# A change to a kernel

A Trainium2 kernel in Tile. Each change is traced through the code before it is run; then its result is given, and at the end why.

## The inputs

From the reference program:

~~~python
D_MODEL = 2048
BATCH = 1
SEQ = 256
DEPTH = 1
CTX_LEN = 256
GRID_W = 64
MIX_W = 2 * D_MODEL
SSD_W = MIX_W // 2
SSD_HEADS = 32
SSD_HEAD_DIM = SSD_W // SSD_HEADS
SSD_GROUPS = 8
SSD_STATE = 128
SSD_CHUNK = 128
CONV_W = 5
MLP_W = MIX_W - SSD_W
MLP_GROUPS = 16
MLP_GROUP_DIM = MLP_W // MLP_GROUPS
MLP_CHUNK = 128
GN = SSD_GROUPS * SSD_STATE
XBC_W = SSD_W + 2 * GN
DT_W = 2 * SSD_HEADS
IN_W = XBC_W + DT_W + SSD_W + 3 * MLP_W
EPS = 1e-6
kernel_name = "hybrid_ssd_chunkmlp_prefix_dit"
_drawn_inputs = setup_inputs
def setup_inputs(seed: int = 0) -> dict:
    key = jax.random.key(seed)
    ks = jax.random.split(key, 20)
    D = D_MODEL
    nrm = jax.random.normal
    x = nrm(ks[0], (BATCH, SEQ, D), jnp.float32)
    c = nrm(ks[1], (BATCH, D), jnp.float32)
    ctx = nrm(ks[2], (BATCH, CTX_LEN, D), jnp.float32)
    c_ctx = nrm(ks[3], (D,), jnp.float32)
    w_ada = nrm(ks[4], (DEPTH, D, 3 * D), jnp.float32) * (0.5 * D ** -0.5)
    b_ada = 0.01 * nrm(ks[5], (DEPTH, 3 * D), jnp.float32)
    g_pre = 1.0 + 0.05 * nrm(ks[6], (DEPTH, D), jnp.float32)
    g_post = 1.0 + 0.05 * nrm(ks[7], (DEPTH, D), jnp.float32)
    w_in = nrm(ks[8], (DEPTH, D, IN_W), jnp.float32) * D ** -0.5
    conv_w = nrm(ks[9], (DEPTH, CONV_W, XBC_W), jnp.float32) * CONV_W ** -0.5
    conv_b = 0.01 * nrm(ks[10], (DEPTH, XBC_W), jnp.float32)
    u_dt = jax.random.uniform(ks[11], (DEPTH, 2, SSD_HEADS), jnp.float32)
    dt0 = jnp.exp(u_dt * (np.log(0.1) - np.log(0.001)) + np.log(0.001))
    dt_bias = dt0 + jnp.log(-jnp.expm1(-dt0))
    a_log = jnp.log(jax.random.uniform(ks[12], (DEPTH, 2, SSD_HEADS), jnp.float32, 1.0, 16.0))
    d_skip = 1.0 + 0.1 * nrm(ks[13], (DEPTH, SSD_HEADS), jnp.float32)
    g_ssd = 1.0 + 0.05 * nrm(ks[14], (DEPTH, SSD_W), jnp.float32)
    g_v = 1.0 + 0.05 * nrm(ks[15], (DEPTH, MLP_W), jnp.float32)
    w_s = nrm(ks[16], (DEPTH, MLP_GROUPS, MLP_CHUNK, MLP_CHUNK), jnp.float32) * (0.5 * MLP_CHUNK ** -0.5)
    b_s = 1.0 + 0.05 * nrm(ks[17], (DEPTH, MLP_GROUPS, MLP_CHUNK), jnp.float32)
    g_mlp = 1.0 + 0.05 * nrm(ks[18], (DEPTH, MLP_W), jnp.float32)
    w_out = nrm(ks[19], (DEPTH, MIX_W, D), jnp.float32) * MIX_W ** -0.5
    return {"x": x, "c": c, "ctx": ctx, "c_ctx": c_ctx, "w_ada": w_ada, "b_ada": b_ada,
            "g_pre": g_pre, "g_post": g_post, "w_in": w_in, "conv_w": conv_w, "conv_b": conv_b,
            "dt_bias": dt_bias, "a_log": a_log, "d_skip": d_skip, "g_ssd": g_ssd, "g_v": g_v,
            "w_s": w_s, "b_s": b_s, "g_mlp": g_mlp, "w_out": w_out}
def setup_inputs(seed=0):
    import zlib
    import numpy as np
    out = dict(_drawn_inputs(seed))
    spreads = {}
    factors = {'ctx': 5.583,
     'c_ctx': 5.269,
     'b_ada': 4.933,
     'g_post': 3.74,
     'conv_b': 8.0,
     'd_skip': 5.914,
     'g_ssd': 5.385,
     'g_v': 8.0,
     'b_s': 6.198,
     'g_mlp': 5.461}
    for name, (base, spread) in spreads.items():
        noise = np.random.default_rng([zlib.crc32(name.encode()), seed]).standard_normal(out[name].shape)
        drawn = base * np.exp(spread * noise) if base else spread * noise
        out[name] = __import__('jax').numpy.asarray(drawn.astype(out[name].dtype))
    for name, factor in factors.items():
        out[name] = (out[name] * factor).astype(out[name].dtype)
    return out
~~~

## The kernel

This version passes the check below. Parts that the changes do not touch are left out, as marked.

~~~python
from contextlib import ExitStack
import concourse.bass as bass
import concourse.tile as tile
from concourse import mybir
from concourse.masks import make_identity
from concourse._compat import with_exitstack
F32 = mybir.dt.float32
F32R = mybir.dt.float32r
BF16 = mybir.dt.bfloat16
AF = mybir.ActivationFunctionType
ALU = mybir.AluOpType
PSUM = bass.MemoryType.PSUM
P = 128
D = 2048
KT = D // P
TOK = 512
EPS = 1e-6
NGRP = 8
FIRST = (0, 1, 2, 3, 12, 13, 15)
REST = tuple(i for i in range(32) if i not in FIRST)
NST = len(FIRST)
WST = 64 + NST * P
WH = 64 + 3 * P
NSING = 4
KD = 12
XROW = ((3, 4, 5), (6, 7, 8), (9, 10), (11, 12), (13,), (14, 15))
LAST = (-1, 4, 5, 0, 1, 2, 3, 6)
WSSD = (0, 1, 2, 3, 4, 12, 5, 6, 13, 7, 8, 14, 9, 10, 15, 11)
C_BADA, C_GPRE, C_GSSD, C_GMLP, C_BS, C_CW, C_CB, NPC = 0, 48, 64, 80, 96, 112, 272, 304
def _tile_order():
    order = []
    for g in range(NGRP):
        order += [2 * g, 2 * g + 1, 16 + g, 24 + g]
    return order
@with_exitstack
def tile_hybrid_ssd_mlp(
    ctx: ExitStack,
    tc: tile.TileContext,
    xch: bass.AP,
    xtok: bass.AP,
    ccols: bass.AP,
    crow: bass.AP,
    wada: bass.AP,
    pcols: bass.AP,
# ... lines 45 to 54 left out
):
    nc = tc.nc
    ORDER = _tile_order()
    def mkpool(**kw):
        return tc.tile_pool(reuse_waits="tile", **kw)
    cpool = ctx.enter_context(mkpool(name="cpool", bufs=1))
    hpool = ctx.enter_context(mkpool(name="hpool", bufs=1))
    wp = {}
    def load_raw(src, name):
        raw = wp["raw"].tile([P, 2048], F32, tag="raw", name=name)
        nc.sync.dma_start(raw, src)
        return raw
    def split(raw, n, name):
        hi = wp["spl"].tile([P, n], F32R, tag="hi", name=f"hi_{name}")
        lo = wp["spl"].tile([P, n], F32R, tag="lo", name=f"lo_{name}")
        nc.scalar.copy(hi, raw)
        nc.vector.tensor_tensor(lo, raw, hi.bitcast(F32), op=ALU.subtract)
        return hi, lo
    ypad = ctx.enter_context(mkpool(name="ypad", bufs=1, side="right"))
    ypad.tile([P, 120], F32, name="ypad")
    ypool = ctx.enter_context(mkpool(name="ypool", bufs=1, side="right"))
    y = ypool.tile([P, 2, D], F32, tag="big16", name="y")
    st = ExitStack()
    stx = st.enter_context(mkpool(name="stx", bufs=1, side="right"))
    wp["spl"] = st.enter_context(mkpool(name="spl0", bufs=3, side="right"))
    st2 = st.enter_context(mkpool(name="st2", bufs=2, side="right"))
    st3 = st.enter_context(mkpool(name="st3", bufs=3, side="right"))
    stp = st.enter_context(mkpool(name="stp", bufs=1, side="right"))
    wp["raw"] = st.enter_context(mkpool(name="raw0", bufs=6, side="right"))
    pc = cpool.tile([P, NPC], F32, name="pc")
    nc.scalar.dma_start(pc, pcols)
    dtc = stp.tile([P, 64], F32, name="dtc")
    ident = cpool.tile([P, P], F32, name="ident")
    make_identity(nc, ident)
    ones = cpool.tile([P, P], F32, name="ones")
    nc.vector.memset(ones, 1.0)
    def tri(pool, name, sgn, strict):
        t = pool.tile([P, P], F32, name=name)
        nc.gpsimd.memset(t, 1.0)
        nc.gpsimd.affine_select(
            out=t, in_=t, pattern=[[sgn, P]], compare_op=ALU.is_gt if strict else ALU.is_ge,
            fill=0.0, base=0, channel_multiplier=-sgn,
        )
        return t
    tri_le = tri(cpool, "tri_le", 1, False)
    tri_ge = tri(cpool, "tri_ge", -1, False)
    tri_lt = tri(cpool, "tri_lt", 1, True)
    tri_gt = tri(cpool, "tri_gt", -1, True)
    dsk = cpool.tile([P, 32], F32, name="dsk")
    hab = stp.tile([P, KT, 2, 2], F32, name="hab")
    bab = stp.tile([P, KT, 2], F32, name="bab")
    nc.vector.tensor_scalar(bab[:, :, 0], pc[:, C_BADA + 16 : C_BADA + 32], 1.0, None, op0=ALU.add)
    nc.vector.tensor_copy(bab[:, :, 1], pc[:, C_BADA : C_BADA + 16])
    gate = cpool.tile([P, 48], F32, name="gate")
    nc.gpsimd.memset(gate, 0.0)
    cpool.tile([P, 64], F32, name="cpad")
    hhi = [hpool.tile([P, TOK], F32R, name=f"hhi{k}") for k in range(KT)]
    hlo = [hpool.tile([P, TOK], F32R, name=f"hlo{k}") for k in range(KT)]
    def mm3(ps, whi, wlo, k, start, stop, lat_only=False):
        s = slice(256, 512) if lat_only else slice(0, 512)
        nc.tensor.matmul(ps, lhsT=whi, rhs=hhi[k][:, s], start=start, stop=False)
        nc.tensor.matmul(ps, lhsT=whi, rhs=hlo[k][:, s], start=False, stop=False)
        nc.tensor.matmul(ps, lhsT=wlo, rhs=hhi[k][:, s], start=False, stop=stop)
    def bc(ap, axis, n):
        u = ap.unsqueeze(axis)
        shp = list(u.shape)
        shp[axis] = n
        return u.to_broadcast(shp)
    def yseg(j):
        return y[:, j // 4, (j % 4) * 512 : (j % 4 + 1) * 512]
    zq = (yseg(2), yseg(3), yseg(7)[:, 0:256])
    zdt = yseg(1)
    slot = (1, 2, 0, 3)
    zt, e = yseg(5)[:, 0:256], yseg(5)[:, 256:512]
    s1, pl = yseg(6)[:, 0:256], yseg(6)[:, 256:512]
    s2 = yseg(4)[:, 0:256]
    at = y[:, 0, 256:512].rearrange("p (t h) -> p t h", t=4)
    fold = yseg(7)[:, 256:320]
    A = yseg(7)[:, 320:384]
    nc.vector.tensor_reduce(fold, ident.rearrange("p (g m) -> p m g", g=2), axis=mybir.AxisListType.X, op=ALU.add)
    acp = ctx.enter_context(mkpool(name="acp", bufs=2, space=PSUM))
    sps = ctx.enter_context(mkpool(name="sps", bufs=6, space=PSUM))
    def spt(shape, name):
        return sps.tile(shape, F32, tag="s", name=name)
    xT = stx.tile([P, KT, TOK], F32, name="xT")
    epsc = stp.tile([P, 1], F32, name="epsc")
    nc.vector.memset(epsc, EPS)
    sc = stp.tile([P, KT, 32], F32, name="sc")
    nc.vector.memset(sc, 0.0)
    sc2 = stp.tile([P, KT, 2], F32, name="sc2")
    nc.sync.dma_start(sc2, ccols)
    crw = wp["raw"].tile([P, 2048], F32, tag="raw", name="crw")[0:1, 0:1024].rearrange("o (v k) -> o v k", v=2)
    nc.sync.dma_start(crw, crow[:, KD * P :].unsqueeze(0))
    cb, cbj = (yseg(2), yseg(3)), yseg(0)
    part = {}
    sel = stp.tile([P, 4, 32], F32, name="sel")
    nc.vector.tensor_reduce(sel[:, 0], ident.rearrange("p (g m) -> p m g", g=4), axis=mybir.AxisListType.X, op=ALU.add)
    nc.vector.tensor_copy(sel[:, 1:4], bc(sel[:, 0], 1, 3))
    ada_raw = {}
    UNITS = [(kt,) for kt in range(NSING)] + [(m, m + 1) for m in range(NSING, KT, 2)]
    def ada_place(ci):
        if ci < 2 * NSING:
            return ci // 2, 64, 8 * (ci % 2), 8
        return (ci - 2 * NSING) // 4 + NSING, 128, 4 * (ci % 4 - 1), 4
    def ada_load(*cs):
        for ci in cs:
            ada_raw[ci] = load_raw(wada[ci], f"ada_{ci}")
    ada_ps = {}
    def ada_rows(c):
        u, k0 = c // 2, 8 * (c % 2)
        if k0 == 0:
            ada_ps[u] = spt([P, 512], f"psada{u}")
        ps = ada_ps[u]
        raw = ada_raw.pop(c)
        for kk in range(8):
            g = kk % 4
            nc.tensor.matmul(ps[32 * g : 32 * g + 32, 0:256], lhsT=sc[:, k0 + kk, :], rhs=raw[:, kk * 256 : (kk + 1) * 256],
                             start=k0 == 0 and kk < 4, stop=k0 > 0 and kk >= 4)
    def ada_keep(u):
        cp = st2.tile([P, 256], F32, tag="cp", name=f"adac{u}")
        nc.vector.tensor_copy(cp, ada_ps[u][:, 0:256])
        ada_ps[u] = cp, ada_ps[u][:, 256:260]
    def ada_sum(u):
        cp, pt = ada_ps[u]
        for q in range(2):
            nc.tensor.matmul(pt[:, 2 * q : 2 * q + 2], lhsT=cp[:, q * P : (q + 1) * P], rhs=sel[:, 0, 0:2],
                             start=True, stop=True)
    def ada_one(u):
        pt = ada_ps.pop(u)[1]
        for q in range(2):
            nc.scalar.activation(hab[:, u, q, :], pt[:, 2 * q : 2 * q + 2], AF.Identity, bias=bab[:, u, q : q + 1])
    def ada_mm(ci):
        u, n, k0, nk = ada_place(ci)
        if k0 == 0:
            ada_ps[u] = spt([P, 512], f"psada{u}")
        ps = ada_ps[u]
        raw = ada_raw.pop(ci)
        for kk in range(nk):
            k = k0 + kk
            for g in range(4):
                o = (kk * 4 + g) * n
                nc.tensor.matmul(ps[32 * g : 32 * g + 32, 0:n], lhsT=sc[:, k, :], rhs=raw[:, o : o + n],
                                 start=k == 0, stop=k == (KT if u < NSING else KD) - 1)
    def ada_part(u, i):
        q, v = divmod(i, 2)
        if i == 0:
            part[u] = ada_raw.pop(4 * u - 2 * NSING), st2.tile([P, 4, 2], F32, tag="part", name=f"part{u}")
        raw, acc = part[u]
        nc.vector.scalar_tensor_tensor(cbj, raw[:, q * 512 : (q + 1) * 512], 1.0, cb[v], op0=ALU.mult, op1=ALU.mult,
                                       accum_out=acc[:, q, v : v + 1])
    def ada_bias(u):
        acc = part[u][1]
        m = UNITS[u][0]
        nc.vector.tensor_tensor(acc, acc, bc(bab[:, m : m + 2].rearrange("p k q -> p (k q)"), 2, 2), op=ALU.add)
    def ada_fin(u):
        ps = ada_ps.pop(u)
        n = 64 * len(UNITS[u])
        tr = st2.tile([P, 128], F32, tag="row", name=f"adat{u}")
        nc.vector.transpose(tr[:, 0:n], ps[:, 0:n])
        m = UNITS[u][0]
        b = part.pop(u)[1] if u in part else bc(bab[:, m], 2, 2)
        nc.vector.tensor_tensor(hab[:, m : m + n // 64].rearrange("p k q v -> p (k q) v"),
                                tr[:, 0:n].rearrange("p (q r) -> p q r", r=32)[:, :, 0:2], b, op=ALU.add)
    ET = mybir.EngineType
# ... lines 219 to 221 left out
    def wst_load(kt):
        w = st3.tile([P, WST], F32, tag="wst", name=f"wst{kt}")
        nc.sync.dma_start(w, wst[kt])
        wraw[kt] = w
    for t in range(4):
        nc.sync.dma_start(xT[:, 4 * t : 4 * t + 4, :].rearrange("p k t -> p (k t)"), xch[t])
    ada_load(0)
    def ada_load2(c):
        ada_raw[c] = raw = wp["raw"].tile([P, 2048], F32, tag="raw", name=f"ada_{c}")
        for hf in range(2):
            nc.sync.dma_start(raw[:, hf * 1024 : (hf + 1) * 1024], wada[c][:, hf * 1024 : (hf + 1) * 1024])
    ada_load2(1)
    wraw[0] = st3.tile([P, WST], F32, tag="wst", name="wst0")
    for a, b in ((0, WH), (WH, WST)):
        nc.sync.dma_start(wraw[0][:, a:b], wst[0][:, a:b])
    ada_load(2)
    ada_load2(3)
    wst_load(1)
    ada_load(4, 5)
    nc.scalar.activation(sc[:, :, 0:2], sc2, AF.Silu)
    nc.scalar.activation(crw, crw, AF.Silu)
    nc.scalar.activation(sc2[:, 0, 0:1], epsc, AF.Sqrt)
    psw = spt([P, 512], "psw")
    def warm(*ns):
        for n in ns:
            nc.tensor.matmul(psw[:, 0:n], lhsT=ones, rhs=ones[:, 0:1].to_broadcast([P, n]), start=True, stop=True)
    warm(512, 512, 512)
    for v in range(2):
        pcv = acp.tile([P, 512], F32, tag="acc", name=f"pscb{v}")
        nc.tensor.matmul(pcv, lhsT=ones[0:1, :], rhs=crw[:, v], start=True, stop=True)
        nc.scalar.copy(cb[v], pcv)
    pss = spt([P, TOK], "pss")
    for k in range(KT):
        sq = yseg((1, 6, 0, 4, 5)[k % 5])
        if k % 2:
            nc.vector.tensor_tensor(sq, xT[:, k, :], xT[:, k, :], op=ALU.mult)
        else:
            nc.scalar.activation(sq, xT[:, k, :], AF.Square)
        g = k % 4
        nc.tensor.matmul(pss[32 * g : 32 * g + 32, :], lhsT=ones[:, 0:32], rhs=sq, start=k < 4, stop=k >= KT - 4)
        if g == 3:
            warm(512)
            if k < 12:
                warm(256)
    rb, ss4 = yseg(4), yseg(5)
    nc.vector.transpose(ss4, pss)
    psb = spt([P, KT], "psb")
    nc.tensor.matmul(psb, lhsT=sel.rearrange("p g m -> p (g m)"), rhs=ss4.rearrange("p (b i) -> p b i", i=32)[:, :, 0],
                     start=True, stop=True)
    rc = stp.tile([P, KT], F32, name="rc")
    nc.scalar.activation(rc, psb, AF.Sqrt, bias=epsc, scale=1.0 / D)
    nc.vector.reciprocal(rc, rc)
    nc.vector.tensor_copy(ss4.rearrange("p (b i) -> p b i", i=32), bc(rc, 2, 32))
    nc.vector.transpose(rb, ss4)
    ada_mm(0)
    ada_mm(1)
    warm(512, 512)
    psdt = spt([P, TOK], "psdt")
    psx = []
    for i in range(6):
        psx.append(spt([P, 512], f"psx{i}") if i < 4 else acp.tile([P, 512], F32, tag="acc", name=f"psx{i}"))
    psx.append(psx[3][:, 256:512])
    psx[3] = psx[3][:, 0:256]
    sp0 = {}
    def split_hi(kt, a=0, b=WST):
        if a == 0:
            sp0[kt] = (wp["spl"].tile([P, WST + 64], F32R, tag="hi", name=f"hi_st{kt}"),
                       wp["spl"].tile([P, WST - 64], F32R, tag="lo", name=f"lo_st{kt}"))
        nc.scalar.copy(sp0[kt][0][:, 64 + a : 64 + b], wraw[kt][:, a:b])
    def split_dt(kt):
        hi = sp0[kt][0]
        nc.vector.tensor_tensor(hi[:, 0:64], wraw[kt][:, 0:64], hi[:, 64:P].bitcast(F32), op=ALU.subtract)
    def split_lo(kt, a=64, b=WST):
        hi, lo = sp0[kt]
        nc.vector.tensor_tensor(lo[:, a - 64 : b - 64], wraw[kt][:, a:b], hi[:, 64 + a : 64 + b].bitcast(F32), op=ALU.subtract)
    def scale_x(kt):
        nc.vector.scalar_tensor_tensor(xT[:, kt, :], xT[:, kt, :], pc[:, C_GPRE + kt : C_GPRE + kt + 1], rb,
                                       op0=ALU.mult, op1=ALU.mult)
    def make_h(kt):
        sl = (slice(256, 512), slice(0, 256))
        for t in (hhi[kt], xT[:, kt, :]):
            for v, s in enumerate(sl):
                nc.scalar.activation(t[:, s], xT[:, kt, s], AF.Identity, bias=hab[:, kt, 1, v : v + 1],
                                     scale=hab[:, kt, 0, v : v + 1])
    def make_hl(kt):
        nc.vector.tensor_tensor(hlo[kt], xT[:, kt, :], hhi[kt].bitcast(F32), op=ALU.subtract)
    def dt_tok():
        nc.scalar.copy(zdt, psdt)
        ps = spt([P, 4, 64], "pstok")
        for t in range(4):
            nc.tensor.matmul(ps[:, slot[t], :], lhsT=zdt[:, t * P : (t + 1) * P], rhs=fold, start=True, stop=True)
        nc.vector.tensor_tensor(zt.rearrange("p (t h) -> p t h", t=4), ps, bc(dtc, 1, 4), op=ALU.add)
    def row_steps(kt):
        m = [("m", i) for i in range(-1, NST)]
        if kt == KT - 1:
            out_ = [("m", i) for i in LAST]
            out_.insert(3, ("t", 0))
            for i in range(2):
                out_.insert(out_.index(("m", 4 + i)) + 1, ("z", i))
            return out_
        n = kt + 1
        c_, d_, l_, h_, e_ = [(w, n) for w in ("c", "d", "l", "h", "e")]
        m0 = [("m", -1), ("p", 0), ("p", 1), ("p", 2), ("w", 0), ("q", 0), ("q", 1), ("q", 2)]
        m1 = [("m", i) for i in range(3, NST)]
        u = (n - NSING) // 2 + NSING
        x = [("x", k) for k in XROW[kt]] if kt < len(XROW) else []
        p = 4 * u - 2 * NSING
        if n < NSING:
            r = [("r", 2 * n), ("r", 2 * n + 1)]
            q = 8 if n == 1 else 6
            v = [("v", (NSING, i)) for i in range(4)] if n == NSING - 1 else []
            return (m0[:q] + r + [c_, ("k", n), d_, ("l1", n)] + m1[:1] + [("g", n), ("o", n), h_, ("l2", n)] + x[:1]
                    + [e_] + x[1:] + v + m0[q:] + m1[1:])
        if kt % 2 == 0:
            v = [("v", (u + 1, i)) for i in range(4)] if n + 1 < KT else []
            return [e_, c_, d_, l_] + v + x + m0 + m1
        v = [("v", (u, i)) for i in range(4, 8)] + [("b", u)]
        a = [("a", c) for c in range(p + 1, p + 4)]
        t = v + [("f", u), h_, d_, l_, e_] + x + [("h", n + 1)]
        if n == NSING:
            return m0[:5] + a[:2] + m0[5:] + m1[:1] + a[2:] + [c_] + t + m1[1:]
        return a[:1] + m0 + a[1:] + [c_] + t + m1
    STEPS = {"a": ada_mm, "f": ada_fin, "v": lambda ui: ada_part(*ui), "b": ada_bias, "r": ada_rows, "x": scale_x, "e": make_hl, "k": ada_keep, "g": ada_sum, "o": ada_one,
             "h": make_h, "c": split_hi, "d": split_dt, "l": split_lo,
             "l1": lambda n: split_lo(n, 64, WH), "l2": lambda n: split_lo(n, WH)}
    def dt_mm(kt, low):
        nc.tensor.matmul(psdt, lhsT=sp0[kt][0][:, 0:P], rhs=(hhi, hlo)[low][kt], start=kt == 0 and not low,
                         stop=kt == KT - 1 and bool(low))
    def step(kt, what, i):
        if what in STEPS:
            STEPS[what](i)
# ... lines 353 to 385 left out
    for kt in range(KT):
        cs = (2 * kt + 6, 2 * kt + 7) if kt + 3 < KT else ()
        if kt < NSING - 2:
            wst_load(kt + 2)
        ada_load(*cs)
        if NSING - 2 <= kt < KT - 2:
            wst_load(kt + 2)
        if kt == 5:
            nc.sync.dma_start(dtc, dtp[0:1].partition_broadcast(P))
            nc.sync.dma_start(A, dtp[1:2].partition_broadcast(P))
            nc.sync.dma_start(dsk, dskip.partition_broadcast(P))
        for what, i in row_steps(kt):
            step(kt, what, i)
    st.close()
    wp["raw"] = ctx.enter_context(mkpool(name="rawp", bufs=4))
    wp["spl"] = ctx.enter_context(mkpool(name="splp", bufs=4))
    cvs = ExitStack()
    drp = ctx.enter_context(mkpool(name="drp", bufs=1, space=bass.MemoryType.DRAM))
# ... lines 404 to 412 left out
    def load_to(n):
        while pos[0] < min(n, len(stream)):
            raws[pos[0]] = load_raw(stream[pos[0]], f"w{pos[0]}")
            pos[0] += 1
    def raw_half(u):
        load_to(u // 2 + 3)
        return raws[u // 2][:, (u % 2) * 1024 : (u % 2 + 1) * 1024]
    def split_hi(u):
        raw = raw_half(u)
        hi = wp["spl"].tile([P, 1024], F32R, tag="hi", name=f"hi_w{u}")
        nc.scalar.copy(hi, raw)
        halves[u] = (hi, None)
    def split_lo(u):
        hi = halves[u][0]
        lo = wp["spl"].tile([P, 1024], F32R, tag="lo", name=f"lo_w{u}")
        nc.vector.tensor_tensor(lo, raw_half(u), hi.bitcast(F32), op=ALU.subtract)
        halves[u] = (hi, lo)
    def split_to(n):
        while pos[1] < min(n, 2 * len(stream)):
            u = pos[1]
            raw = raw_half(u)
            if u in hold:
                for q in range(2):
                    rq, t = raw[:, q * 512 : (q + 1) * 512], hold[u] + q
                    nc.scalar.copy(hhi[t], rq)
                    nc.vector.tensor_tensor(hlo[t], rq, hhi[t].bitcast(F32), op=ALU.subtract)
            else:
                halves[u] = split(raw, 1024, f"w{u}")
            pos[1] += 1
    def half(u):
        if pos[1]:
            split_to(u + 4)
        else:
            later(0.1, lambda: split_hi(u + 3))
            later(1.4, lambda: split_lo(u + 3))
        return halves.pop(u)
    queue = []
    now = [0.0]
    seq = [0]
    def later(dt, fn):
        queue.append((now[0] + dt, seq[0], fn))
        seq[0] += 1
    def pump(dt=0.0, flush=False):
        now[0] += dt
        while True:
            due = [q for q in queue if flush or q[0] <= now[0]]
            if not due:
                return
            q = min(due)
            queue.remove(q)
            q[2]()
    done = {}
    def conv_tile(i, src, d0, ds):
# ... lines 466 to 470 left out
        T = {}
        def tap0():
            if ch < 16:
                o = cv3.tile([P, n], F32, tag="xs", name=f"xbc{i}")
            else:
                o = cv2.tile([P, n], F32, tag="cs" if lat else "bs", name=f"xbc{i}")
            nc.scalar.activation(o, src, AF.Identity, bias=pc[:, C_CB + i : C_CB + i + 1], scale=cw[:, 2:3])
            T["o"] = o
# ... lines 479 to 492 left out
        def silu():
            nc.scalar.activation(T["o"], T["o"], AF.Silu)
            done[i] = T["o"]
        later(d0, tap0)
        later(d0 + 0.9, taps)
        later(d0 + ds, silu)
    dtt = cv1.tile([P, 4, 64], F32, name="dtt")
    ed = cv1.tile([P, 384], F32, name="ed")
    acol = yseg(7)[:, 384:512].rearrange("p (a h) -> p a h", a=4)
    arow = yseg(6)[0:32].rearrange("p (a q) -> p a q", a=4)
    acs = drp.tile([32, 4 * P], F32, name="acs")
    eu = ed.rearrange("p (u h) -> p u h", h=32)
    def wctx(t, d):
        return eu[:, 4 + t if d == 0 else t]
    def wlt(d):
        return eu[:, 3 - d]
    eac = ed[:, 192:320].rearrange("p (c d h) -> p c d h", c=2, d=2)
    eat = ed[:, 320:384].rearrange("p (d h) -> p d h", d=2)
    def dt_all():
# ... lines 512 to 527 left out
        nc.vector.scalar_tensor_tensor(dtt.rearrange("p t h -> p (t h)"), zt, 0.0, pl, op0=ALU.max, op1=ALU.add)
        nc.vector.scalar_tensor_tensor(at, dtt, -1.0, bc(A, 1, 4), op0=ALU.mult, op1=ALU.mult)
        split_lo(2)
    def dt_decay():
# ... lines 532 to 534 left out
        terms = [
            (tri_lt, slice(0, 3), slice(3, 8, 2)),
            (tri_gt, slice(3, 6), slice(0, 5, 2)),
            (ones, slice(1, 5, 3), slice(3, 5)),
            (tri_le, slice(6, 9, 2), slice(0, 7, 6)),
            (tri_ge, slice(7, 10, 2), slice(1, 8, 6)),
            (ones, slice(10, 12), slice(0, 8, 7)),
        ]
        for n, (m, dst, src) in enumerate(terms):
            nc.tensor.matmul(pu[:, dst, :], lhsT=m, rhs=a8[:, src, :], start=n == 0, stop=n == len(terms) - 1)
        nc.scalar.activation(ed, psd, AF.Exp)
    def dt_weights():
        d8 = dtt.rearrange("p t (d h) -> p (t d) h", d=2)
        nc.vector.tensor_tensor(eu[:, 0:3], eu[:, 0:3], d8[:, 3:8:2], op=ALU.mult)
        nc.vector.tensor_tensor(eu[:, 3:6], eu[:, 3:6], d8[:, 0:5:2], op=ALU.mult)
    def dt_rows():
        psa = spt([32, 4, P], "psa")
        for d in range(2):
            for c in range(2):
                nc.tensor.matmul(psa[:, d * 2 + c, :], lhsT=at[:, 3 * c, d * 32 : (d + 1) * 32],
                                 rhs=tri_le if d == 0 else tri_ge, start=True, stop=True)
        nc.scalar.copy(arow, psa)
    def dt_out():
        nc.gpsimd.dma_start(acs, arow.rearrange("h a q -> h (a q)"))
        row_load(0)
    def dt_cols():
        pst = spt([P, 4, 32], "pst")
        for a in range(4):
            nc.tensor.transpose(pst[:, a, :], arow[:, a, :], ident[0:32, 0:32])
        nc.scalar.mul(acol, pst, -1.0)
    rows_ = {}
    def row_load(g):
        if g >= NGRP:
            return
        R = cv1.tile([P, 4, 2, 2, P], F32, tag="R", name=f"R{g}")
        nc.gpsimd.dma_start(R.rearrange("p h d c q -> p (h d c q)"),
                            acs[4 * g : 4 * g + 4, :].rearrange("h x -> (h x)").unsqueeze(0).partition_broadcast(P))
        rows_[g] = R
    gs_ = {}
    def hp(ap):
        return ap.rearrange("p (h q) -> p h q", h=4)
    def ssd_x(g, xi):
        S = gs_.setdefault(g, {})
        if xi == 0:
            S["xk"] = cv2.tile([P, 4, 256], F32, tag="xk", name=f"xk{g}")
        xk = S["xk"]
        xt = done.pop(4 * g + xi)
        p = spt([P, 4, P], f"ptx{g}{xi}")
        for t in range(4):
            nc.tensor.transpose(p[:, t, :], xt[:, t * P : (t + 1) * P], ident)
        S["ptx", xi] = p
    def ssd_xc(g, xi):
        nc.scalar.copy(gs_[g]["xk"][:, :, xi * P : (xi + 1) * P], gs_[g]["ptx", xi])
    def ssd_w(g):
        S = gs_[g]
        xk, h4 = S["xk"], slice(4 * g, 4 * g + 4)
        xw = cv1.tile([P, 2, 2, 256], F32, tag="xw", name=f"xw{g}")
        for t in range(2):
            for d in range(2):
                nc.gpsimd.tensor_tensor(hp(xw[:, t, d, :]), hp(xk[:, t, :]), bc(wctx(t, d)[:, h4], 2, 64), op=ALU.mult)
        xl = cv1.tile([P, 2, 256], F32, tag="xl", name=f"xl{g}")
        for d in range(2):
            nc.gpsimd.tensor_tensor(hp(xl[:, d, :]), hp(xk[:, 2 + d, :]), bc(wlt(d)[:, h4], 2, 64), op=ALU.mult)
        S["xw"], S["xl"] = xw, xl
    def ssd_b(g):
        bt = done[4 * g + 2]
        bk = cv1.tile([P, 4, P], F32, tag="bk", name=f"bk{g}")
        p = spt([P, 4, P], f"ptb{g}")
        for t in range(4):
            nc.tensor.transpose(p[:, t, :], bt[:, t * P : (t + 1) * P], ident)
        S = gs_.setdefault(g, {})
        S["bk"], S["ptb"] = bk, p
    def ssd_bc(g):
        nc.scalar.copy(gs_[g]["bk"], gs_[g]["ptb"])
    def ssd_d(g, c, h2):
        R = rows_[g]
        for h in (h2, h2 + 1):
            for d in range(2):
                nc.scalar.activation(R[:, h, d, c, :], R[:, h, d, c, :], AF.Identity,
                                     bias=acol[:, 2 * d + c, 4 * g + h : 4 * g + h + 1])
    def ssd_min(g, c):
        R = rows_[g]
        if c == 0:
            gs_.setdefault(g, {})["E"] = cv1.tile([P, 2, 4, P], F32, tag="E", name=f"E{g}")
        nc.vector.tensor_tensor(gs_[g]["E"][:, c], R[:, :, 0, c, :], R[:, :, 1, c, :], op=ALU.min)
        if c == 1:
            row_load(g + 1)
    def ssd_e(g):
        E = gs_[g]["E"]
        nc.scalar.activation(E, E, AF.Exp)
    def plan_d(d0, g, step):
        if g < NGRP:
            for n in range(4):
                later(d0 + n * step, lambda n=n: ssd_d(g, n // 2, 2 * (n % 2)))
    def plan_e(d0, g):
        if g < NGRP:
            later(d0, lambda: ssd_min(g, 0))
            later(d0 + 0.7, lambda: ssd_min(g, 1))
            later(d0 + 2, lambda: ssd_e(g))
    def ssd_cb(g):
        S = gs_[g]
        bt, ct = done[4 * g + 2], done[4 * g + 3]
        pcb = spt([P, 2, P], f"pcb{g}")
        for c in range(2):
            nc.tensor.matmul(pcb[:, c, :], lhsT=bt[:, 256 + c * P : 384 + c * P], rhs=ct[:, c * P : (c + 1) * P],
                             start=True, stop=True)
        S["pcb"] = pcb
    def ssd_cbm(g):
        S = gs_[g]
        cbf = cv1.tile([P, 2, P], F32, tag="cbf", name=f"cbf{g}")
        cbb = cv1.tile([P, 2, P], F32, tag="cbb", name=f"cbb{g}")
        nc.vector.tensor_tensor(cbb, S["pcb"], bc(tri_ge, 1, 2), op=ALU.mult)
        nc.vector.tensor_tensor(cbf, S["pcb"], bc(tri_le, 1, 2), op=ALU.mult)
        S["cbf"], S["cbb"] = cbf, cbb
    def ssd_states(g):
        S = gs_[g]
        bk, xw, xl = S["bk"], S["xw"], S["xl"]
        psc = spt([P, 2, 256], f"psc{g}")
        for t in range(2):
            nc.tensor.matmul(psc, lhsT=bk[:, t, :], rhs=xw[:, t], start=t == 0, stop=t == 1)
        psl = spt([P, 2, 256], f"psl{g}")
        for d in range(2):
            nc.tensor.matmul(psl[:, d, :], lhsT=bk[:, 2 + d, :], rhs=xl[:, d, :], start=True, stop=True)
        S["psc"], S["psl"] = psc, psl
    def ssd_hc(g):
        S = gs_[g]
        S["hs"] = cv1.tile([P, 2, 2, 256], F32, tag="hs", name=f"hs{g}")
        nc.scalar.copy(S["hs"].rearrange("p c d x -> p (c d) x")[:, 0:4:3, :], S["psc"])
    def ssd_hd(g):
        hs, h4 = gs_[g]["hs"], slice(4 * g, 4 * g + 4)
        for d in range(2):
            c = 1 - d
            nc.gpsimd.tensor_tensor(hp(hs[:, c, d, :]), hp(hs[:, 1 - c, d, :]), bc(eat[:, d, h4], 2, 64), op=ALU.mult)
    def ssd_hl(g):
        S = gs_[g]
        for d in range(2):
            hd = S["hs"][:, 1 - d, d, :]
            nc.vector.tensor_tensor(hd, S["psl"][:, d, :], hd, op=ALU.add)
    def ssd_mb(g, c):
        S = gs_[g]
        M = cv1.tile([P, 4, P], F32, tag="M", name=f"M{g}{c}")
        nc.gpsimd.tensor_tensor(M, bc(S["cbb"][:, c, :], 1, 4),
                                bc(dtt[:, 3 * c, 32 + 4 * g : 36 + 4 * g], 2, P), op=ALU.mult)
        S["M"] = M
    def ssd_m(g, c):
        S = gs_[g]
        E, M = S["E"], S["M"]
        for h in range(4):
            nc.vector.scalar_tensor_tensor(M[:, h, :], S["cbf"][:, c, :], dtt[:, 3 * c, 4 * g + h : 4 * g + h + 1],
                                           M[:, h, :], op0=ALU.mult, op1=ALU.add)
        nc.vector.tensor_tensor(E[:, c], M, E[:, c], op=ALU.mult)
    def yg(g, c):
        return y[:, c, g * 256 : (g + 1) * 256]
    def ssd_sk(g):
        for c in range(2):
            nc.gpsimd.tensor_tensor(hp(yg(g, c)), hp(gs_[g]["xk"][:, 2 + c, :]), bc(dsk[:, 4 * g : 4 * g + 4], 2, 64),
                                    op=ALU.mult)
    def ssd_o(g):
        S = gs_[g]
        ct, hs = done[4 * g + 3], S["hs"]
        S["pso"] = [spt([P, 2, 256], f"pso{g}{c}") for c in range(2)]
        for c in range(2):
            nc.tensor.matmul(S["pso"][c], lhsT=ct[:, c * P : (c + 1) * P], rhs=hs[:, c], start=True, stop=True)
    def ssd_yo(g, c):
        S = gs_[g]
        h4 = slice(4 * g, 4 * g + 4)
        yo = cv1.tile([P, 2, 256], F32, tag=f"yo{c}", name=f"yo{g}{c}")
        nc.vector.tensor_tensor(yo.rearrange("p d (h q) -> p d h q", h=4),
                                S["pso"][c].rearrange("p d (h q) -> p d h q", h=4),
                                bc(eac[:, c, :, h4], 3, 64), op=ALU.mult)
        S["yo", c] = yo
    def ssd_ya(g, c):
        yo = gs_[g]["yo", c]
        for d in range(2):
            nc.gpsimd.tensor_tensor(yg(g, c), yg(g, c), yo[:, d, :], op=ALU.add)
    def ssd_yd(g):
        S = gs_[g]
        E, xk = S["E"], S["xk"]
        ps = spt([P, 2, 2, P], f"psy{g}")
        for c in range(2):
            for q in range(2):
                for hh in range(2):
                    h = 2 * q + hh
                    nc.tensor.matmul(ps[64 * hh : 64 * hh + 64, c, q, :], lhsT=xk[:, 2 + c, h * 64 : (h + 1) * 64],
                                     rhs=E[:, c, h, :], start=True, stop=True)
        S["psy"] = ps
    def ssd_yc(g):
        S = gs_[g]
        S["yc"] = cv1.tile([P, 2, 2, P], F32, tag="M", name=f"yc{g}")
        nc.scalar.copy(S["yc"], S["psy"])
    def ssd_yt(g):
        S = gs_[g]
        S["pty"] = spt([P, 2, 2, P], f"pty{g}")
        for c in range(2):
            for q in range(2):
                nc.tensor.transpose(S["pty"][:, c, q, :], S["yc"][:, c, q, :], ident)
    def ssd_yf(g):
        ya = y[:, :, g * 256 : (g + 1) * 256]
        nc.vector.tensor_tensor(ya, ya, gs_[g]["pty"].rearrange("p c q k -> p c (q k)"), op=ALU.add)
# ... lines 734 to 761 left out
    later(9.2, dt_cols)
    later(2.5, lambda: nc.scalar.copy(zq[2], psx[6]))
    plan_tile(0, psx[0], 5, ds=7.5, tx=9.5)
    plan_tile(1, psx[1], 12.5, ds=8.5, tx=12.3)
# ... lines 766 to 771 left out
    for n, i in enumerate(REST):
        lat = ORDER[i] >= 24
        ps = acp.tile([P, 256 if lat else 512], F32, tag="acc", name=f"psx{i}")
# ... lines 775 to 788 left out
    ssq = cpool.tile([P, 3, 2, 4], F32, name="ssq")
    rr = cpool.tile([P, 3, 2], F32, name="rr")
    def rms(i):
        nc.vector.tensor_reduce(rr[:, i, :], ssq[:, i], axis=mybir.AxisListType.X, op=ALU.add)
        nc.vector.tensor_scalar(rr[:, i, :], rr[:, i, :], 1.0 / D, EPS, op0=ALU.mult, op1=ALU.add)
        nc.scalar.activation(rr[:, i, :], rr[:, i, :], AF.Sqrt)
        nc.vector.reciprocal(rr[:, i, :], rr[:, i, :])
    lt = ExitStack()
    gs = ExitStack()
    L_ = {}
    def open_lat():
        cvs.close()
        L_["big"] = ctx.enter_context(mkpool(name="big", bufs=2, side="right"))
        L_["lt2"] = lt.enter_context(mkpool(name="lt2", bufs=2))
        gsp = gs.enter_context(mkpool(name="gsp", bufs=1))
        L_["vt"] = L_["big"].tile([P, 2, D], F32, tag="b16", name="vt")
        L_["cb2"] = gsp.tile([P, D], F32, name="cb2")
        L_["junk2"] = gsp.tile([P, D], BF16, name="junk2")
        nc.gpsimd.dma_start(L_["cb2"], crow[0:1].partition_broadcast(P))
        nc.scalar.activation(L_["cb2"], L_["cb2"], AF.Silu)
    def gate_tile(j):
        raw = load_raw(wada[2 * KT + j], f"gate{j}")
        nc.vector.scalar_tensor_tensor(L_["junk2"], raw, 1.0, L_["cb2"], op0=ALU.mult, op1=ALU.mult,
                                       accum_out=gate[:, j : j + 1])
    def gate_bcast():
        gs.close()
        gp = ctx.enter_context(mkpool(name="gp", bufs=1, side="right"))
        G = gp.tile([P, D], F32, name="G")
        L_["G"] = G
        nc.gpsimd.dma_start(G, gpost.partition_broadcast(P))
        nc.vector.tensor_tensor(gate[:, 0:16], gate[:, 0:16], pc[:, C_BADA + 32 : C_BADA + 48], op=ALU.add)
        nc.vector.tensor_copy(gate[:, 32:48], gate[:, 0:16])
        gh = gp.tile([48, P], F32R, name="gh")
        gl = gp.tile([48, P], F32R, name="gl")
        g1 = gp.tile([48, P], F32R, name="g1")
        gd = gp.tile([48, 4, P], F32R, name="gd")
        gk = gp.tile([48, KT], F32, name="gk")
        nc.scalar.copy(g1, ones[0:48])
        nc.vector.tensor_tensor(gk, ident[0:48, 0:16], ident[0:48, 32:48], op=ALU.add)
        def rows():
            ps = spt([48, P], "psgt")
            nc.tensor.matmul(ps, lhsT=gate, rhs=ident, start=True, stop=True)
            nc.scalar.copy(gh, ps)
            nc.vector.tensor_tensor(gl, ps, gh.bitcast(F32), op=ALU.subtract)
            nc.vector.tensor_copy(gh[32:48], gl[32:48].bitcast(F32))
        def expand(j):
            nc.vector.tensor_tensor(gd, bc(gh.bitcast(F32), 1, 4), bc(gk[:, 4 * j : 4 * j + 4], 2, P), op=ALU.mult)
        def spread(j):
            p = spt([P, 512], f"pg{j}")
            nc.tensor.matmul(p, lhsT=g1, rhs=gd, start=True, stop=True)
            gb = G[:, j * 512 : (j + 1) * 512]
            nc.vector.tensor_tensor(gb, p, gb, op=ALU.mult)
            if j < 3:
                expand(j + 1)
# ... lines 843 to 846 left out
    def trans_split(src, j4, pair, gcol, dst_hi, dst_lo, nm):
        p = spt([P, 2, 256], f"pt{nm}{j4}{pair}")
        for jj in range(2):
            j = j4 * 4 + pair * 2 + jj
            for tk in range(2):
                nc.tensor.transpose(p[:, jj, tk * P : (tk + 1) * P], src[:, tk, j * P : (j + 1) * P], ident)
        for jj in range(2):
            j = j4 * 4 + pair * 2 + jj
            gc = pc[:, gcol + j : gcol + j + 1]
            nc.scalar.mul(dst_hi(j), p[:, jj, :], gc)
            nc.vector.scalar_tensor_tensor(dst_lo(j), p[:, jj, :], gc, dst_hi(j).bitcast(F32),
                                           op0=ALU.mult, op1=ALU.subtract)
    def lat_v(j4, pa):
        cols = slice(j4 * 512, (j4 + 1) * 512)
        for tk in range(2):
            nc.scalar.copy(L_["vt"][:, tk, cols], pa[tk])
            sqj = L_["lt2"].tile([P, 512], BF16, tag="sqj", name=f"sqv{j4}{tk}")
            nc.scalar.activation(sqj, pa[tk], AF.Square, accum_out=ssq[:, 0, tk, j4 : j4 + 1])
        if j4 == 3:
            rms(0)
    def lat_vn(j4):
        cols = slice(j4 * 512, (j4 + 1) * 512)
        gvb = L_["lt2"].tile([P, 512], F32, tag="gvb", name=f"gvb{j4}")
        nc.gpsimd.dma_start(gvb, gv[:, cols].partition_broadcast(P))
        ws = L_["lt2"].tile([P, 4, P], F32, tag="ws", name=f"ws{j4}")
        nc.gpsimd.dma_start(ws, wsp[:, 4 * j4 : 4 * j4 + 4, :])
        for tk in range(2):
            vb = L_["vt"][:, tk, cols]
            nc.vector.scalar_tensor_tensor(vb, vb, rr[:, 0, tk : tk + 1], gvb, op0=ALU.mult, op1=ALU.mult)
        L_["ws"] = ws
    def lat_sg(j4):
        ws = L_["ws"]
        L_["sg"] = []
        for tk in range(2):
            p = spt([P, 512], f"psg{j4}{tk}")
            for gi in range(4):
                g = 4 * j4 + gi
                nc.tensor.matmul(p[:, gi * P : (gi + 1) * P], lhsT=ws[:, gi, :],
                                 rhs=L_["vt"][:, tk, g * P : (g + 1) * P], start=True, stop=True)
            L_["sg"].append(p)
    def lat_u(j4, pa):
        for tk in range(2):
            ub = L_["lt2"].tile([P, 512], F32, tag="uz", name=f"ub{j4}{tk}")
            nc.scalar.copy(ub, pa[tk])
            p = L_["sg"][tk]
            for gi in range(4):
                g = 4 * j4 + gi
                s = slice(gi * P, (gi + 1) * P)
                nc.vector.scalar_tensor_tensor(L_["vt"][:, tk, g * P : (g + 1) * P], p[:, s],
                                               pc[:, C_BS + g : C_BS + g + 1], ub[:, s], op0=ALU.add, op1=ALU.mult)
    def lat_z(kind, j4, pa):
        src = L_["vt"] if kind == 2 else y
        cols = slice(j4 * 512, (j4 + 1) * 512)
        if kind == 3 and j4 == 0:
            L_["yah"] = L_["big"].tile([P, KT, 256], F32R, tag="b16", name="yah")
            L_["yal"] = L_["big"].tile([P, KT, 256], F32R, tag="b16", name="yal")
        for tk in range(2):
            sz = L_["lt2"].tile([P, 512], F32, tag="uz", name=f"sz{kind}{j4}{tk}")
            nc.scalar.activation(sz, pa[tk], AF.Silu)
            tb = src[:, tk, cols]
            nc.vector.tensor_tensor(tb, tb, sz, op=ALU.mult)
            sqj = L_["lt2"].tile([P, 512], BF16, tag="sqj", name=f"sq{kind}{j4}{tk}")
# ... lines 909 to 911 left out
    def lat_t(kind, j4, pair):
        if kind == 2:
            trans_split(L_["vt"], j4, pair, C_GMLP, lambda j: hhi[j][:, 0:256], lambda j: hlo[j][:, 0:256], "m")
        else:
            yah, yal = L_["yah"], L_["yal"]
            trans_split(y, j4, pair, C_GSSD, lambda j: yah[:, j, :], lambda j: yal[:, j, :], "a")
    base = 2 * len(REST)
    for blk in range(16):
        kind, j4 = divmod(blk, 4)
        if blk == 0:
            pa = [acp.tile([P, 512], F32, tag="acc", name="pa00"), spt([P, 512], "pa01")]
        elif blk % 2 == 0:
            pa = [acp.tile([P, 512], F32, tag="acc", name=f"pa{blk}{tk}") for tk in range(2)]
# ... lines 925 to 929 left out
        for u in range(8):
# ... lines 931 to 940 left out
            if blk == 0 and u == 7:
                pump(flush=True)
                man.close()
                pos[1] = max(halves) + 1
# ... lines 945 to 957 left out
    base += 128
    pump(flush=True)
    lt.close()
    op1 = ctx.enter_context(mkpool(name="op1", bufs=1))
    op2 = ctx.enter_context(mkpool(name="op2", bufs=2))
    G, yah, yal = L_["G"], L_["yah"], L_["yal"]
    ob = ypool.tile([P, 2, D], F32, tag="big16", name="ob")
    oss = op1.tile([P, 2, 5], F32, name="oss")
    ro = op1.tile([P, 2], F32, name="ro")
    def oproj(hf, banks, order):
        live = {}
# ... lines 969 to 981 left out
    def ofinish(tk, b, c0=0, n=512, own=None):
        t = slice(tk * P, (tk + 1) * P)
        p = bk1[tk * 4 + b][:, c0 : c0 + n] if own is None else own
        for j in range(12, 16):
            wh, wl = (h[4 * (j - 12) + b][:, c0 : c0 + n] for h in (hhi, hlo))
            nc.tensor.matmul(p, lhsT=yah[:, j, t], rhs=wh, start=own is not None and j == 12, stop=False)
            nc.tensor.matmul(p, lhsT=yah[:, j, t], rhs=wl, start=False, stop=False)
            nc.tensor.matmul(p, lhsT=yal[:, j, t], rhs=wh, start=False, stop=j == 15)
    plain = [(j, tk, b) for j in range(16) for b2 in (0, 2) for tk in range(2) for b in (b2, b2 + 1)]
    bk0 = [acp.tile([P, 512], F32, tag="acc", name=f"pm{i}") if i < 2 else spt([P, 512], f"pm{i}") for i in range(8)]
# ... lines 992 to 995 left out
    bk1 = [acp.tile([P, 512], F32, tag="acc", name=f"pq{i}") if i < 2 else spt([P, 512], f"pq{i}") for i in range(8)]
# ... lines 997 to 1000 left out
    epso = op1.tile([P, 2], F32, name="epso")
# ... lines 1002 to 1004 left out
    def o_add(p, tk, c0, n):
        o = ob[:, tk, c0 : c0 + n]
        nc.vector.scalar_tensor_tensor(o, p, rr[:, 2, tk : tk + 1], o, op0=ALU.mult, op1=ALU.add)
    def o_sq(tk, i, c0, n):
        sqj = op2.tile([P, 512], BF16, tag="sqo", name=f"sqo{tk}{i}")
        nc.scalar.activation(sqj[:, 0:n], ob[:, tk, c0 : c0 + n], AF.Square, accum_out=oss[:, tk, i : i + 1])
    def o_gate(tk, c0, n):
        b, q = divmod(c0, 512)
        if q == 0:
            ogs[tk, b] = op2.tile([P, 512], F32, tag="og", bufs=5, name=f"og{tk}{b}")
        nc.vector.tensor_tensor(ogs[tk, b][:, q : q + n], ob[:, tk, c0 : c0 + n], L_["G"][:, c0 : c0 + n], op=ALU.mult)
    def o_sum(tk, b):
        o_add(bk1[tk * 4 + b], tk, 512 * b, 512)
        o_sq(tk, b, 512 * b, 512)
        o_gate(tk, 512 * b, 512)
    def o_rec(tk):
        nc.vector.reciprocal(ro[:, tk : tk + 1], ro[:, tk : tk + 1])
    def o_out(tk, b, q):
        cs = slice(b * 512, (b + 1) * 512)
        xb = xf[tk][:, cs]
        nc.vector.scalar_tensor_tensor(xb, ogs[tk, b], ro[:, tk : tk + 1], xb, op0=ALU.mult, op1=ALU.add)
        q.dma_start(out[tk * P : (tk + 1) * P, cs], xb)
# ... lines 1027 to 1030 left out
    pr = acp.tile([P, 512], F32, tag="acc", name="pr")[:, 0:256]
# ... lines 1032 to 1038 left out
    for b in range(3):
        o_out(0, b, nc.scalar if b % 2 else nc.sync)
        if b == 0:
            o_sum(1, 0)
# ... lines 1043 to 1045 left out
    px = spt([P, 512], "px")
    nc.tensor.matmul(px, lhsT=ident, rhs=xf[1][:, 1024:1536], start=True, stop=False)
    o_add(bk1[7], 1, 1536, 512)
    o_sq(1, 3, 1536, 256)
# ... lines 1050 to 1058 left out
    dg = op1.tile([P, P], F32, name="dg")
    nc.scalar.mul(dg, ident, ro[:, 1:2])
    nc.tensor.matmul(px, lhsT=dg, rhs=ogs[1, 2], start=False, stop=True)
    for b in (0, 1, 3):
        o_out(1, b, nc.sync)
    xb = xf[1][:, 1024:1536]
    nc.scalar.copy(xb, px)
    nc.scalar.dma_start(out[P : 2 * P, 1024:1536], xb)
    man.close()
_INS = ["xch", "xtok", "ccols", "crow", "wada", "pcols", "dtp", "dskip", "gpost", "gv", "wst", "wxbc", "wlat", "wsp", "wout"]
_OUTS = [((256, 2048), "float32")]
def _layout(i):
    import numpy as np
    i = {k: np.asarray(v) for k, v in i.items()}
    x, c, cx = i["x"][0], i["c"][0], i["ctx"][0]
    w_in, w_out, w_ada = i["w_in"][0], i["w_out"][0], i["w_ada"][0]
    order = _tile_order()
    a = {}
    xc = np.concatenate([cx, x], axis=0)
    a["xch"] = xc.T.reshape(4, 4, P, TOK).transpose(0, 2, 1, 3).reshape(4, P, D)
    a["xtok"] = x.reshape(2, P, D)
    a["ccols"] = np.stack([c.reshape(KT, P).T, i["c_ctx"].reshape(KT, P).T], axis=2)
    wada = np.empty((48, P, D), w_ada.dtype)
    ss = w_ada[:, : 2 * D].reshape(KT, P, 2, KT, 4, 32)[:, :, ::-1].transpose(0, 1, 4, 3, 2, 5)
    sd = w_ada[KD * P :, : 2 * D].reshape((KT - KD) * P, 2, KT, P)[:, ::-1].transpose(0, 2, 1, 3)
    for kt in range(NSING):
        r = ss[:, :, :, kt] if kt == 0 else ss[:, :, :, kt].transpose(0, 1, 3, 2, 4)
        wada[2 * kt : 2 * kt + 2] = r.reshape(2, 8, P, 256).transpose(0, 2, 1, 3).reshape(2, P, D)
    for m in range(NSING, KT, 2):
        wada[2 * m] = sd[:, m : m + 2].transpose(3, 1, 2, 0).reshape(P, D)
        wada[2 * m + 1 : 2 * m + 4] = ss[:KD, :, :, m : m + 2].reshape(3, 4, P, 512).transpose(0, 2, 1, 3).reshape(3, P, D)
    wada[32:] = w_ada[:, 2 * D :].reshape(KT, P, 16, P).transpose(2, 3, 0, 1).reshape(16, P, D)
    a["wada"] = wada
    cw = i["conv_w"][0].reshape(5, 32, P)[:, order].transpose(2, 1, 0).reshape(P, 160)
    cb = i["conv_b"][0].reshape(32, P)[order].T
    a["pcols"] = np.concatenate(
        [i["b_ada"][0].reshape(48, P).T, i["g_pre"][0].reshape(KT, P).T, i["g_ssd"][0].reshape(KT, P).T,
         i["g_mlp"][0].reshape(KT, P).T, i["b_s"][0].T, cw, cb], axis=1)
    a["dtp"] = np.stack([i["dt_bias"][0].reshape(64), i["a_log"][0].reshape(64)])
    a["dskip"] = i["d_skip"].reshape(1, 32)
    a["gpost"] = i["g_post"].reshape(1, D)
    a["gv"] = i["g_v"].reshape(1, D)
    a["crow"] = np.stack([c.reshape(D), i["c_ctx"].reshape(D)])
    wk = w_in.reshape(KT, P, -1)
    xbc = wk[:, :, :4096].reshape(KT, P, 32, P)[:, :, order]
    a["wst"] = np.concatenate([wk[:, :, 4096:4160], xbc[:, :, list(FIRST)].reshape(KT, P, NST * P)], axis=2)
    a["wxbc"] = xbc[:, :, list(REST)].transpose(2, 1, 0, 3).reshape(len(REST), P, D)
    cols = {"z": 4160, "u": 6208, "v": 8256, "m": 10304}
    blocks = []
    for n in "vumz":
        w = wk[:, :, cols[n] : cols[n] + 2048].reshape(4, 4, P, 4, 512)
        blocks.append(w.transpose(3, 0, 2, 1, 4).reshape(16, P, 2048))
    a["wlat"] = np.concatenate(blocks, axis=0)
    a["wsp"] = i["w_s"][0].transpose(2, 0, 1)
    a["wout"] = w_out.reshape(32, P, D)
    return a
def kernel(**inputs):
    import numpy as _np
    import concourse.bacc as _bacc
    import concourse.tile as _tile
    from concourse import mybir as _mybir
# ... lines 1120 to 1123 left out
    for name in _INS:
        a = _np.ascontiguousarray(laid[name])
        arrays[f"in_{name}_dram"] = a
        args.append(nc.dram_tensor(f"in_{name}_dram", a.shape, _mybir.dt.from_np(a.dtype), kind="ExternalInput").ap())
    for n, (shape, dtype) in enumerate(_OUTS):
        dt = _mybir.dt.from_np(_np.dtype(dtype))
        args.append(nc.dram_tensor(f"out_{n}_dram", shape, dt, kind="ExternalOutput").ap())
    with _tile.TileContext(nc) as tc:
        tile_hybrid_ssd_mlp(tc, *args)
    r = _run(nc, [arrays], core_ids=[0])
    return r.results[0]["out_0_dram"].reshape(1, 256, 2048)
~~~

## The check

Each version is built for the chip and then run in the instruction-level simulator with its race detector on. The run must end, and the outputs must be finite and agree with the reference within bounds. A version can fail by a data race, a semaphore race, a deadlock, NaN or inf, wrong values, a read of memory that it has not written, or a refusal by the build. The simulator fills memory that was never written with NaN and refuses most reads of bytes that still belong to an earlier tile. Tile gives a tile its slot at its first write; tiles of one tag take their slots in the order in which the code first writes them, while other ready work may be reordered; a deadlock over slots is found when the kernel is built.

## Change 1, to the kernel above

~~~diff
--- before.py
+++ after.py
@@ -23,7 +23,7 @@
 WH = 64 + 3 * P
 NSING = 4
 KD = 12
-XROW = ((3, 4, 5), (6, 7, 8), (9, 10), (11, 12), (13,), (14, 15))
+XROW = ((3, 4, 5), (6, 7, 8), (9,), (10, 11), (12, 13), (14, 15))
 LAST = (-1, 4, 5, 0, 1, 2, 3, 6)
 WSSD = (0, 1, 2, 3, 4, 12, 5, 6, 13, 7, 8, 14, 9, 10, 15, 11)
 C_BADA, C_GPRE, C_GSSD, C_GMLP, C_BS, C_CW, C_CB, NPC = 0, 48, 64, 80, 96, 112, 272, 304
@@ -143,8 +143,6 @@
     nc.vector.memset(sc, 0.0)
     sc2 = stp.tile([P, KT, 2], F32, name="sc2")
     nc.sync.dma_start(sc2, ccols)
-    crw = wp["raw"].tile([P, 2048], F32, tag="raw", name="crw")[0:1, 0:1024].rearrange("o (v k) -> o v k", v=2)
-    nc.sync.dma_start(crw, crow[:, KD * P :].unsqueeze(0))
     cb, cbj = (yseg(2), yseg(3)), yseg(0)
     part = {}
     sel = stp.tile([P, 4, 32], F32, name="sel")
@@ -239,24 +237,30 @@
     wst_load(1)
     ada_load(4, 5)
     nc.scalar.activation(sc[:, :, 0:2], sc2, AF.Silu)
-    nc.scalar.activation(crw, crw, AF.Silu)
     nc.scalar.activation(sc2[:, 0, 0:1], epsc, AF.Sqrt)
     psw = spt([P, 512], "psw")
     def warm(*ns):
         for n in ns:
             nc.tensor.matmul(psw[:, 0:n], lhsT=ones, rhs=ones[:, 0:1].to_broadcast([P, n]), start=True, stop=True)
     warm(512, 512, 512)
+    pcv = [acp.tile([P, 512], F32, tag="acc", name=f"pscb{v}") for v in range(2)]
     for v in range(2):
-        pcv = acp.tile([P, 512], F32, tag="acc", name=f"pscb{v}")
-        nc.tensor.matmul(pcv, lhsT=ones[0:1, :], rhs=crw[:, v], start=True, stop=True)
-        nc.scalar.copy(cb[v], pcv)
+        dgc = yseg(4 + v)
+        nc.vector.tensor_tensor(dgc.rearrange("p (k q) -> p k q", k=KT - KD), bc(ident, 1, KT - KD),
+                                bc(sc[:, KD:, v], 2, P), op=ALU.mult)
+        nc.tensor.matmul(pcv[v], lhsT=ones, rhs=dgc, start=True, stop=True)
+    nc.scalar.copy(cb[0], pcv[0])
+    sqr = wp["raw"].tile([P, 2048], F32, tag="raw", name="sqr")
+    sqs = [sqr[:, q * 512 : (q + 1) * 512] for q in range(4)] + [yseg(1), yseg(6), yseg(0)]
     pss = spt([P, TOK], "pss")
     for k in range(KT):
-        sq = yseg((1, 6, 0, 4, 5)[k % 5])
+        sq = sqs[k % 7]
         if k % 2:
             nc.vector.tensor_tensor(sq, xT[:, k, :], xT[:, k, :], op=ALU.mult)
         else:
             nc.scalar.activation(sq, xT[:, k, :], AF.Square)
+            if k == 0:
+                nc.scalar.copy(cb[1], pcv[1])
         g = k % 4
         nc.tensor.matmul(pss[32 * g : 32 * g + 32, :], lhsT=ones[:, 0:32], rhs=sq, start=k < 4, stop=k >= KT - 4)
         if g == 3:
@@ -330,8 +334,8 @@
             r = [("r", 2 * n), ("r", 2 * n + 1)]
             q = 8 if n == 1 else 6
             v = [("v", (NSING, i)) for i in range(4)] if n == NSING - 1 else []
-            return (m0[:q] + r + [c_, ("k", n), d_, ("l1", n)] + m1[:1] + [("g", n), ("o", n), h_, ("l2", n)] + x[:1]
-                    + [e_] + x[1:] + v + m0[q:] + m1[1:])
+            return (m0[:q] + r + [c_, ("k", n), d_, ("l1", n)] + m1[:1] + [("g", n), ("o", n), h_, ("l2", n)] + (v[:2] or x[:1])
+                    + [e_] + v[2:] + (x if v else x[1:]) + m0[q:] + m1[1:])
         if kt % 2 == 0:
             v = [("v", (u + 1, i)) for i in range(4)] if n + 1 < KT else []
             return [e_, c_, d_, l_] + v + x + m0 + m1
@@ -804,7 +808,7 @@
         L_["vt"] = L_["big"].tile([P, 2, D], F32, tag="b16", name="vt")
         L_["cb2"] = gsp.tile([P, D], F32, name="cb2")
         L_["junk2"] = gsp.tile([P, D], BF16, name="junk2")
-        nc.gpsimd.dma_start(L_["cb2"], crow[0:1].partition_broadcast(P))
+        nc.gpsimd.dma_start(L_["cb2"], crow.partition_broadcast(P))
         nc.scalar.activation(L_["cb2"], L_["cb2"], AF.Silu)
     def gate_tile(j):
         raw = load_raw(wada[2 * KT + j], f"gate{j}")
@@ -1098,7 +1102,7 @@
     a["dskip"] = i["d_skip"].reshape(1, 32)
     a["gpost"] = i["g_post"].reshape(1, D)
     a["gv"] = i["g_v"].reshape(1, D)
-    a["crow"] = np.stack([c.reshape(D), i["c_ctx"].reshape(D)])
+    a["crow"] = c.reshape(1, D)
     wk = w_in.reshape(KT, P, -1)
     xbc = wk[:, :, :4096].reshape(KT, P, 32, P)[:, :, order]
     a["wst"] = np.concatenate([wk[:, :, 4096:4160], xbc[:, :, list(FIRST)].reshape(KT, P, NST * P)], axis=2)
~~~

### Trace

1. The hunks, in order.
   - `XROW` changes which row calls `scale_x` for k = 9 to 13.
   - The tile `crw` (pool `raw0`, tag `raw`) and its DMA are removed.
   - The Silu on `crw` is removed. `pcv` becomes a list of two `acp` tiles. New products go to `dgc` in `yseg(4)` and `yseg(5)`. `cb[1]` is copied inside the square loop.
   - A new tile `sqr` (pool `raw0`, tag `raw`) gives the squares four segments, with `yseg(1)`, `yseg(6)` and `yseg(0)` as the other three, and the index is `k % 7`.
   - `row_steps` reorders `v`, `x` and `e` for n < 4.
   - `crow` becomes one row of D, read as `crow.partition_broadcast(P)`.

2. `XROW`. The new rows are 3,4,5 / 6,7,8 / 9 / 10,11 / 12,13 / 14,15, so each k from 3 to 15 appears once. The earliest `make_h` for 9 comes with the odd rows: row kt=7 has n=8 and issues `("h", 8)` and `("h", 9)`, while `scale_x(9)` is at kt=2. The last pair, 14 and 15, is scaled at kt=5, long before its use. Every scaling comes before its `make_h`; this hunk is sound.

3. The diagonal products. `bc(ident, 1, 4)` is [P,4,128]; `sc[:, KD:, v]` is [P,4] and widens to [P,4,128]; `dgc` is 512 columns viewed as [P,4,128]. The product holds `sc[p,12+k,v]` at p = q and zero elsewhere. The matmul with `ones` as lhsT sums over p, so every partition gets `sc[q,12+k,v]` at column k*128+q. The layout's `sd` puts channel k*128+p last in `wada[2 * m]`, so `cb[v]` lines up with what `ada_part` multiplies. `ccols` stacks c first and c_ctx second, the same order as the old `crow` rows. `sc[:, :, 0:2]` is written by the Silu activation before this. The output is 512 fp32, one bank, which meets the Trainium skill's PSUM limit of one bank per matmul. The values are right.

4. The two `pcv` tiles. `acp` has bufs=2 and nothing of tag `acc` is first written earlier, so both slots are free. Their next users are `psx4` and `psx5`, which come after the copies `nc.scalar.copy(cb[0], pcv[0])` and `nc.scalar.copy(cb[1], pcv[1])`. Neither copy depends on a later `acc` tile, so there is no cycle here.

5. The segments of y. `dgc` occupies segments 4 and 5, later overwritten as `rb` and `ss4`. Segments 0, 1 and 6 hold squares; 2 and 3 hold `cb`. `ss4` is written by the transpose of `pss`, after the products have been read by matmuls. All are regions of one tracked tile `y`, so the orderings follow from its accesses.

6. The slots of tag `raw`. The pool is `mkpool(name="raw0", bufs=6, side="right")`. First writes in the new code order:
   - `ada_load(0)`: `ada_0`, slot 1.
   - `ada_load2(1)`: `ada_1`, slot 2.
   - `ada_load(2)`: `ada_2`, slot 3.
   - `ada_load2(3)`: `ada_3`, slot 4.
   - `ada_load(4, 5)`: `ada_4` and `ada_5`, slots 5 and 6.
   - `sqr`: first write at k = 0, `nc.scalar.activation(sq, xT[:, k, :], AF.Square)` with `sq = sqs[0]`. It is the seventh tile.

   In the former code `crw` was first and `ada_5` was seventh. `ada_5` needed only `crw` to be released, and the readers of `crw` were two early matmuls that depended on no other raw tile. Now the seventh is `sqr`, so one of `ada_0` to `ada_5` must be released before the first square is written.

7. Who releases those six? `ada_0` and `ada_1` are read only in `ada_mm(0)` and `ada_mm(1)`, called after the whole norm block. `ada_2` to `ada_5` are not read by `ada_part`, whose raw index `4 * u - 2 * NSING` begins at 8 for u = 4; they are read by `ada_rows`: `ada_rows(2)` and `ada_rows(3)` come in row kt=0, where n=1, and 4 and 5 in row kt=1. So all six readers are matmuls in `ada_mm` or `ada_rows`. Lines 219 to 221 are left out, but they stand before the first `ada_load`, so no read of these tiles can stand there.

8. Can `ada_mm(0)` be moved ahead of the squares, as ready work may be? Its operands `sc` and `ada_0` are ready early. Its destination is `ada_ps[0] = spt([P, 512], "psada0")`, tag `s`. Tiles of that tag are first written in code order: `psw` by `warm(512, 512, 512)`, then `pss` by the k = 0 norm matmul, then `psb`, then `psada0`.

   `pss` is first written by `nc.tensor.matmul(pss[32 * g : 32 * g + 32, :], lhsT=ones[:, 0:32], rhs=sq, ...)` at k = 0, whose `rhs` is `sqr[:, 0:512]`. `psb` is written from `ss4`, which is the transpose of the finished `pss`. Hence `psada0` cannot be first written before the squares in `sqr` exist, even though `sps` has six buffers and only three are in use.

9. The circle closes. The write of `sqr` waits for a raw slot. The slot waits for the matmuls of `ada_mm(0)` and `ada_mm(1)` or of a later `ada_rows`. `ada_mm(0)` waits, through the order of tag `s`, for `psb` and `pss`. `pss` waits for the write of `sqr`. `psada1` and `psada2`, for `ada_2` to `ada_5`, stand later still in tag `s`, so no other slot opens. Could `sqr` get its slot ahead of `ada_5`? No: the `ada_load(4, 5)` DMAs write their tiles before the square in the code, and first writes within tag `raw` keep that order. The first six also wait for nothing, so they fill the pool.

10. The row reorder. At kt=2, n=3, `v` holds parts 0 to 3 of u=4, reading `ada_8`, loaded at kt=1 by `cs = (8, 9)`. The list becomes `v[:2]`, `e`, `v[2:]`, then all of `x`, so each entry appears once. For n=1 and 2, `v` is empty and the list is `x[:1]`, `e`, `x[1:]` as before. This is sound by itself.

11. `crow` with one row: `crow.partition_broadcast(P)` reads the same 2048 values as the former `crow[0:1]`, and the second row has no printed reader left. This hunk closes.

12. Weighing. The arithmetic, row order and layout hold. The slot circle of steps 6 to 9 does not depend on timing: six raw tiles fill six slots, and the seventh stands before the only work that frees any. The forecast is a deadlock over slots, found when the kernel is built.

Verdict before the run: it deadlocks (chance of passing: 5 in 100).

### Result

The version deadlocked.

~~~text
DeadlockException: Deadlock detected!
Tile sqr_204 (needed by I-206, InstActivation from kernel.py::261) is waiting for a slot of tag 'raw' of pool 'raw0' (bufs=6); all of that tag's slots are held by ada_0_172, ada_1_174, ada_2_180, ada_3_182, ada_4_187, ada_5_189.
Tile wst3_412 (needed by I-413, InstDMACopy from kernel.py::222) is waiting for a slot of tag 'wst' of pool 'st3' (bufs=3); all of that tag's slots are held by wst0_177, wst1_185, wst2_346.
If the tiles on a line above must be live at the same time, raise bufs= for their tag or give some of them another tag.
  line 1135, in kernel: with _tile.TileContext(nc) as tc:
~~~

## Trying a fix

Steps 6 to 9 found this fault. `sqr_204` (line 261) is the tile waiting for tag `raw`, bufs=6, held by `ada_0` to `ada_5`. Loading `ada_5` after the squares gives `sqr` the sixth slot. The `wst3_412` wait sits downstream of that circle.

~~~diff
--- before.py
+++ after.py
@@ -236,5 +236,5 @@
     ada_load2(3)
     wst_load(1)
-    ada_load(4, 5)
+    ada_load(4)
     nc.scalar.activation(sc[:, :, 0:2], sc2, AF.Silu)
     nc.scalar.activation(sc2[:, 0, 0:1], epsc, AF.Sqrt)
@@ -268,4 +268,5 @@
             if k < 12:
                 warm(256)
+    ada_load(5)
     rb, ss4 = yseg(4), yseg(5)
     nc.vector.transpose(ss4, pss)
~~~

`sqr` now needs no release, and `ada_5` waits only for the squares' matmuls, which need `xT`, `ones` and `pss`. `ada_6` and `ada_7` still wait for `ada_0` and `ada_1`, read in `ada_mm`. No slot count or space grows. The remaining risk is a fault in the rewritten `cb` products or segments of `y` that the build never reached; their arithmetic looks right, so a pass is expected. Chance of passing: 91 in 100.

The patched version passed the check.

The run confirms that the slot circle is gone and that the new `cb` products and segments pass together; no hunk was tested alone, and the patched version was not run on a chip. The patch cures the fault for the check. It gives up an early start for the load of `ada_5`, which now waits for the readers of `sqr`. Calling the `wst3` wait "downstream" rests partly on left-out lines that likely read `wst0`.

## Why change 1 failed

The rule is that tiles of one tag get their slots at their first writes, in code order, and that once all the tag's slots are held the next tile waits until one of them is released. The check's description states the order, and the message shows the wait. Before the change `crw` came first in tag `raw` and its early readers needed no later raw tile, so its slot went to the seventh tile. Moving only the tile() call of `sqr` would change no first write.

On a chip. The build stops while the instructions are being ordered, so no program exists and nothing reaches a chip.

The trace in hindsight. Steps 6 to 9 decided it, and the slot circle that they find holds. Three side statements are false. Step 1 says `XROW` changes the row "for k = 9 to 13"; comparing the tuples, only 10 (row 2 to 3) and 12 (row 3 to 4) move. Step 1 also says that `row_steps` reorders "for n < 4"; only n=3 changes, since `v` is empty for n=1 and 2, as step 10 says. Step 6 says "the readers of `crw` were two early matmuls"; the in-place `nc.scalar.activation(crw, crw, AF.Silu)` reads it too, so three instructions. None of them affects the finding. Steps 2 to 5, 10 and 11 name no second fault, and the patched version passed with the lines that they treat unchanged.

To carry over. When a change adds a tile to a shared tag, removes one from it or moves a first write, list the tag's first writes in code order against `bufs=`, then check that whatever releases the earlier tiles does not itself wait for the new one, including through the slot order of another tag, here a PSUM one.
